# A change to a kernel

A Trainium2 kernel in Tile. Each change is traced through the code before it is run; then its result is given, and at the end why.

## The inputs

From the reference program:

~~~python
D_MODEL = 1024
BATCH = 1
SEQ = 1024
DEPTH = 1
EPS = 1e-6
D_FF = 2816
MLA_HEADS = 8
MLA_Q_RANK = 384
MLA_KV_RANK = 256
MLA_NOPE = 64
MLA_ROPE = 32
MLA_V = 64
MLA_THETA = 10000.0
MLA_WIDTH = MLA_HEADS * MLA_V
DIL_HEADS = 8
DIL_HEAD_DIM = 64
DIL_PATTERNS = ((128, 1), (512, 4), (2048, 16))
DIL_WIDTH = DIL_HEADS * DIL_HEAD_DIM
ROPE_THETA = 500000.0
ROPE_DIM = DIL_HEAD_DIM // 4
N_BRANCH = 2
Q_BLOCK = 128
NEG = -1e30
IN_SPLITS = (MLA_Q_RANK, MLA_KV_RANK, MLA_ROPE, DIL_WIDTH, DIL_WIDTH, DIL_WIDTH, N_BRANCH * D_MODEL)
IN_DIM = int(sum(IN_SPLITS))
kernel_name = 'hybrid_mla_dilated_macaron_block'
_drawn_inputs = setup_inputs
def setup_inputs(seed: int = 0) -> dict:
    key = jax.random.key(seed)
    ks = iter(jax.random.split(key, 32))
    def w(shape, fan_in):
        return jax.random.normal(next(ks), (DEPTH,) + shape, jnp.float32) * (fan_in ** -0.5)
    def gain(n):
        return 1.0 + 0.05 * jax.random.normal(next(ks), (DEPTH, n), jnp.float32)
    x = jax.random.normal(next(ks), (BATCH, SEQ, D_MODEL), jnp.float32)
    offset = jax.random.randint(next(ks), (BATCH, 1), 0, 4096, dtype=jnp.int32)
    positions = (offset + jnp.arange(SEQ, dtype=jnp.int32)[None, :]).astype(jnp.int32)
    return {
        'x': x,
        'positions': positions,
        'ffn1_pre_g': gain(D_MODEL),
        'ffn1_post_g': gain(D_MODEL),
        'ffn1_w_gate': w((D_MODEL, D_FF), D_MODEL),
        'ffn1_w_up': w((D_MODEL, D_FF), D_MODEL),
        'ffn1_w_down': w((D_FF, D_MODEL), D_FF),
        'mix_pre_g': gain(D_MODEL),
        'w_in': w((D_MODEL, IN_DIM), D_MODEL),
        'b_gate': 0.1 * jax.random.normal(next(ks), (DEPTH, N_BRANCH * D_MODEL), jnp.float32),
        'q_norm_g': gain(MLA_Q_RANK),
        'w_uq': w((MLA_Q_RANK, MLA_HEADS * (MLA_NOPE + MLA_ROPE)), MLA_Q_RANK),
        'kv_norm_g': gain(MLA_KV_RANK),
        'w_uk': w((MLA_KV_RANK, MLA_HEADS * MLA_NOPE), MLA_KV_RANK),
        'w_uv': w((MLA_KV_RANK, MLA_HEADS * MLA_V), MLA_KV_RANK),
        'w_branch_a': w((MLA_WIDTH, D_MODEL), MLA_WIDTH),
        'w_branch_b': w((DIL_WIDTH, D_MODEL), DIL_WIDTH),
        'w_out': w((D_MODEL, D_MODEL), D_MODEL),
        'mix_post_g': gain(D_MODEL),
        'ffn2_pre_g': gain(D_MODEL),
        'ffn2_post_g': gain(D_MODEL),
        'ffn2_w_gate': w((D_MODEL, D_FF), D_MODEL),
        'ffn2_w_up': w((D_MODEL, D_FF), D_MODEL),
        'ffn2_w_down': w((D_FF, D_MODEL), D_FF),
    }
def setup_inputs(seed=0):
    import zlib
    import numpy as np
    out = dict(_drawn_inputs(seed))
    spreads = {}
    factors = {'q_norm_g': 2.949, 'ffn2_post_g': 3.734}
    for name, (base, spread) in spreads.items():
        noise = np.random.default_rng([zlib.crc32(name.encode()), seed]).standard_normal(out[name].shape)
        drawn = base * np.exp(spread * noise) if base else spread * noise
        out[name] = __import__('jax').numpy.asarray(drawn.astype(out[name].dtype))
    for name, factor in factors.items():
        out[name] = (out[name] * factor).astype(out[name].dtype)
    return out
~~~

## The kernel

This version passes the check below. Parts that the changes do not touch are left out, as marked.

~~~python
import heapq
import math
import numpy as np
import concourse.bass as bass
import concourse.tile as tile
from concourse import mybir
F32 = mybir.dt.float32
F32R = mybir.dt.float32r
I32 = mybir.dt.int32
AF = mybir.ActivationFunctionType
ALU = mybir.AluOpType
AX = mybir.AxisListType
S = 1024
D = 1024
DFF = 2816
P = 128
NT = S // P
NK = D // P
EPS = 1e-6
NEG = -1e30
MAGIC = 12582912.0
C_ID = 0
C_B1 = C_ID + 128
C_B23 = C_B1 + 3 * 256
C_SEL = C_B23 + 2 * 256
C_SELT = C_SEL + 4 * 128
C_MJ = C_SELT + 4 * 128
C_INV = C_MJ + 4
C_END = C_INV + 24
def _parts(v, n, bits=12):
    r = []
    for _ in range(n - 1):
        e = math.floor(math.log2(abs(v))) - (bits - 1)
        q = math.trunc(v / 2.0**e) * 2.0**e
        r.append(q)
        v -= q
    r.append(v)
    return r
# ... lines 39 to 43 left out
    def cut(v, n):
        r = []
        for _ in range(n):
            f = float(v)
            if f == 0.0:
                r.append(0.0)
                continue
            e = math.floor(math.log2(abs(f))) - 11
            q = math.trunc(f / 2.0**e) * 2.0**e
            r.append(q)
            v -= decimal.Decimal(q)
        return r
    def residue(n):
        v = decimal.Decimal(n)
        return v - two_pi * (v / two_pi).to_integral_value()
# ... lines 59 to 84 left out
GATES_FROM = 5
class Event:
    def __init__(self, n=1):
        self.left, self.waiting = n, []
class Tokens:
    def __init__(self, n):
        self.free, self.waiting = n, []
class Plan:
    LAG = 0.2
    def __init__(self):
        self.now, self.seq = 0.0, 0
        self.heap, self.busy, self.queue = [], {}, {}
        self.alive = set()
    def _at(self, t, fn):
        self.seq += 1
        heapq.heappush(self.heap, (t, self.seq, fn))
    def spawn(self, gen, rank=5):
        self.alive.add(gen)
        self._at(self.now, lambda: self._step(gen, rank))
    def set(self, ev):
        ev.left -= 1
        if ev.left == 0:
            for fn in ev.waiting:
                self._at(self.now, fn)
            ev.waiting = []
    def release(self, tok, n=1):
        tok.free += n
        while tok.free > 0 and tok.waiting:
            tok.free -= 1
            self._at(self.now, heapq.heappop(tok.waiting)[2])
    def _step(self, gen, rank):
        while True:
            try:
                w = next(gen)
            except StopIteration:
                self.alive.discard(gen)
                return
            go = lambda: self._step(gen, rank)
            if isinstance(w, Event):
                if w.left <= 0:
                    continue
                w.waiting.append(go)
            elif isinstance(w, Tokens):
                if w.free > 0:
                    w.free -= 1
                    continue
                self.seq += 1
                heapq.heappush(w.waiting, (rank, self.seq, go))
            elif isinstance(w, tuple):
                self.seq += 1
                heapq.heappush(self.queue.setdefault(w[0], []), (rank, self.seq, w, go))
                self._serve(w[0])
            else:
                self._at(self.now + w, go)
            return
    def _serve(self, eng):
        q = self.queue.get(eng)
        if not q or self.busy.get(eng, 0.0) > self.now:
            return
        _, _, (_, dur, write), go = heapq.heappop(q)
        write()
        end = self.now + dur
        self.busy[eng] = end
        self._at(end, lambda: self._serve(eng))
        self._at(end + (2.0 if eng == "dma" else self.LAG), go)
    def run(self):
        while self.heap:
            self.now, _, fn = heapq.heappop(self.heap)
            fn()
        stuck = [(g.__name__, g.gi_frame.f_lineno) for g in self.alive]
        assert not stuck, f"processes wait for ever: {stuck}"
def build(tc, a, consts, out, dbg=None):
    from contextlib import ExitStack
    with ExitStack() as es:
        _build(tc, es, a, consts, out, dbg)
def _build(tc, es, a, consts, out, dbg):
    nc = tc.nc
    sb = es.enter_context(tc.tile_pool(name="sb", bufs=1))
    pp = es.enter_context(tc.tile_pool(name="pp", bufs=1, space=bass.MemoryType.PSUM))
    dr = es.enter_context(tc.tile_pool(name="dr", bufs=1, space=bass.MemoryType.DRAM))
    V, A, G, T = nc.vector, nc.scalar, nc.gpsimd, nc.tensor
# ... lines 166 to 168 left out
    NU = 30
    cnt = [0]
    def nm(s):
        cnt[0] += 1
        return f"{s}_{cnt[0]}"
    def slot(shape, dt=F32, name="u"):
        return sb.tile(shape, dt, tag="u", bufs=NU, name=nm(name))
    def half_slot(shape, dt=F32, name="t"):
        return sb.tile(shape, dt, tag="t", bufs=4, name=nm(name))
    def small(shape, dt=F32, name="m", bufs=4):
        return sb.tile(shape, dt, tag=f"m_{name}", bufs=bufs, name=nm(name))
    def two_banks():
        return pp.tile([P, 2, 512], F32, tag="s", bufs=2, name=nm("s"))
    def bank():
        return pp.tile([P, 512], F32, tag="b", bufs=4, name=nm("b"))
    def keep(shape, dt=F32, name="c"):
        return sb.tile(shape, dt, tag=name, name=name)
    S2 = Tokens(2)
    B1 = Tokens(4)
    def pe(cols, fn):
        return ("pe", cols / 2400.0, fn)
    def act(n, fn):
        return ("act", 0.1 + n * 0.00085, fn)
    def dve(n, fn):
        return ("dve", 0.07 + n * 0.00105, fn)
    def dve2(n, fn):
        return ("dve", 0.07 + n * 0.00058, fn)
    def pool(n, fn):
        return ("pool", 0.15 + n * 0.0021, fn)
    def dma(kb, fn):
        return ("dma", kb / 350.0, fn)
    def mm(o, terms):
        n = len(terms)
        for i, (l, r) in enumerate(terms):
            T.matmul(o, l, r, start=(i == 0), stop=(i == n - 1))
    def three(ah, al, bh, bl):
        return [(ah, bh), (ah, bl), (al, bh)]
# ... lines 206 to 209 left out
    V.memset(neg_half, -0.5)
    def rstd_steps(ssq, n, box):
        def write():
            v = small([P, 1], name="var")
            G.tensor_scalar(v, ssq, 1.0 / n, EPS, op0=ALU.mult, op1=ALU.add)
            r = small([P, 1], name="rstd")
            G.tensor_tensor(r, v, neg_half, op=ALU.pow)
            box.append(r)
        yield ("pool", 0.85, write)
    def row_bcast(src, n, name):
        t = slot([P, n], name=name)
        load(t, src[0:1, :].broadcast_to([P, n]))
        return t
    class XT:
        def __init__(self):
            self.h, self.l = [None, None], [None, None]
            self.ready = [Event() for _ in range(NT)]
        def half(self, hf):
            if self.h[hf] is None:
                self.h[hf] = sb.tile([P, NK, 512], F32R, tag="xh", bufs=2, name=nm("xh"))
                self.l[hf] = sb.tile([P, NK, 512], F32R, tag="xl", bufs=2, name=nm("xl"))
            return self.h[hf], self.l[hf]
    def transpose_split(src, hi, lo, n=4, rows=P):
        yield B1
        box = []
        def tr():
            b = bank()
            for i in range(n):
                T.transpose(b[:rows, i * P : (i + 1) * P], src(i), ident)
            box.append(b[:rows, : n * P].rearrange("p (n c) -> p n c", c=P))
        yield pe(n * 256, tr)
        yield act(n * P, lambda: A.copy(hi, box[0]))
        yield dve(n * P, lambda: V.tensor_sub(lo, box[0], hi))
        plan.release(B1)
    def prenorm(src, g, X, t, rank):
        bx, rs = [], []
        def sq():
            xn = slot([P, D], name="xn")
            ssq = small([P, 1], name="ssq")
            A.activation(xn, src, AF.Square, accum_out=ssq)
            bx.extend((xn, ssq))
        yield act(D + 100, sq)
        yield from rstd_steps(bx[1], D, rs)
        xn = bx[0]
        yield dve(D, lambda: V.scalar_tensor_tensor(xn, src, rs[0], g(), op0=ALU.mult, op1=ALU.mult))
        hf, j = divmod(t, 4)
        xh, xl = X.half(hf)
        done = Event(2)
        def part(kb):
            yield from transpose_split(
                lambda i: xn[:, (4 * kb + i) * P : (4 * kb + i + 1) * P],
                xh[:, 4 * kb : 4 * kb + 4, j * P : (j + 1) * P],
                xl[:, 4 * kb : 4 * kb + 4, j * P : (j + 1) * P],
            )
            plan.set(done)
        for kb in range(2):
            spawn(part(kb), rank)
        yield done
        plan.set(X.ready[t])
    def postnorm(y, g, res_src, dst, t, box):
        bx, rs = [], []
        def ld():
            res = slot([P, D], name="res")
            load(res, res_src[t * P : (t + 1) * P, :])
            box.append(res)
        yield dma(512, ld)
        res = box[0]
        def sq():
            junk = slot([P, D], name="junk")
            ssq = small([P, 1], name="ssq")
            A.activation(junk, y, AF.Square, accum_out=ssq)
            bx.append(ssq)
        yield act(D + 100, sq)
        yield from rstd_steps(bx[0], D, rs)
        yield dve(D, lambda: V.scalar_tensor_tensor(y, y, rs[0], g(), op0=ALU.mult, op1=ALU.mult))
        yield dve(D, lambda: V.tensor_add(res, res, y))
        spawn(iter([dma(512, lambda: load(dst[t * P : (t + 1) * P, :], res))]), 3)
    def raw_tile(w, r0, nk, c0, n):
        t = slot([P, nk, n], name="raw")
        load(t, w[r0 : r0 + nk * P, c0 : c0 + n].rearrange("(k p) c -> p k c", p=P))
        return t
    def split(src, hi, lo, n):
        yield act(n, lambda: A.copy(hi, src))
        yield pool(n, lambda: G.tensor_sub(lo, src, hi))
    class Box:
        pass
    def run_now(fn):
        fn()
        return
        yield
    NB = DFF // 256
    def ffn(X, wg, wu, wd, post, started=None):
        raw_tok, wd_raw_tok = Tokens(4), Tokens(1)
        w_tok, wd_tok, hid_tok = Tokens(3), Tokens(2), Tokens(3)
        ws = {(b, c, m): (Box(), Event()) for b in range(NB) for c in range(2) for m in range(2)}
        wds = {(b, c): (Box(), Event()) for b in range(NB) for c in range(2)}
        hid = {(b, c): (Box(), [Event(), Event()]) for b in range(NB) for c in range(2)}
        acc = [None] * NT
        last_done = Event()
        def prep_gu():
            yield 2.0
            for b in range(NB):
                raws = []
                got = Event(4)
                def one(m, kh):
                    yield raw_tok
                    bx = []
                    yield dma(512, lambda: bx.append(raw_tile((wg, wu)[m], 512 * kh, 4, 256 * b, 256)))
                    raws.append((m, kh, bx[0]))
                    plan.set(got)
                for m in range(2):
                    for kh in range(2):
                        yield from one(m, kh)
                rm = {(m, kh): r for m, kh, r in raws}
                for c in range(2):
                    for m in range(2):
                        yield w_tok
                        bx, ev = ws[b, c, m]
                        wh = slot([P, NK, P], F32R, "wh")
                        wl = slot([P, NK, P], F32R, "wl")
                        bx.w = (wh, wl)
                        for kh in range(2):
                            ks = slice(4 * kh, 4 * kh + 4)
# ... lines 333 to 335 left out
        def prep_d():
            for b in range(NB):
                for c in range(2):
                    yield wd_raw_tok
# ... lines 340 to 343 left out
                    def ld():
                        r = slot([P, D], name="rawd")
                        load(r, wd[(2 * b + c) * P : (2 * b + c + 1) * P, :])
                        rb.append(r)
                    yield dma(512, ld)
                    yield wd_tok
                    bx.h, bx.l = slot([P, D], F32R, "wdh"), slot([P, D], F32R, "wdl")
                    yield from split(rb[0], bx.h, bx.l, D)
# ... lines 352 to 358 left out
            def silu():
                bx.sg = half_slot([P, 512], name="sg")
                A.activation(bx.sg, ps[:, 0, :], AF.Silu)
            yield act(512, silu)
            def mul():
                V.tensor_mul(bx.sg, ps[:, 1, :], bx.sg)
            yield dve(512, mul)
            plan.release(S2)
            yield act(512, lambda: A.copy(hb.h[:, cs], bx.sg))
            yield dve(512, lambda: V.tensor_sub(hb.l[:, cs], bx.sg, hb.h[:, cs]))
            plan.set(ev[hf])
        def gu():
            for b in range(NB):
                order = [(c, hf) for c in range(2) for hf in range(2)]
                if b == NB - 1:
                    plan.release(w_tok)
                    order = [(c, hf) for hf in range(2) for c in range(2)]
                for c, hf in order:
                    hb = hid[b, c][0]
                    for t in range(4 * hf, 4 * hf + 4):
                        yield X.ready[t]
                    if not hasattr(hb, "h"):
                        yield hid_tok
                        hb.h, hb.l = slot([P, S], F32R, "hh"), slot([P, S], F32R, "hl")
                    yield S2
                    bs = Box()
                    for m in range(2):
                        wb, ev = ws[b, c, m]
                        yield ev
                        def write():
                            if m == 0:
                                bs.ps = two_banks()
                            wh, wl = wb.w
                            terms = []
                            for k in range(NK):
                                terms += three(wh[:, k, :], wl[:, k, :], X.h[hf][:, k, :], X.l[hf][:, k, :])
                            mm(bs.ps[:, m, :], terms)
                        yield pe(24 * 512, write)
                        if hf == 1:
                            plan.release(w_tok)
                    spawn(epi(b, c, hf, bs), 2)
        def evac(b, t, n, ps, ev):
            ns = slice(512 * n, 512 * n + 512)
            if b == 0:
                if acc[t] is None:
                    acc[t] = slot([P, D], name="acc")
                yield act(512, lambda: A.copy(acc[t][:, ns], ps))
            else:
                yield dve(512, lambda: V.tensor_add(acc[t][:, ns], acc[t][:, ns], ps))
            plan.release(B1)
            plan.set(ev)
        def finish(t, ev):
            yield ev
            yield from post(acc[t], t)
        def down():
            yield rot_ready
            for b in range(NB):
                for c in range(2):
                    yield wds[b, c][1]
                for t in range(NT):
                    if t % 4 == 0:
                        for c in range(2):
                            yield hid[b, c][1][t // 4]
                    if t == 4 and b == NB - 1 and started is not None:
                        plan.set(started)
                    ev = Event(2)
                    ts = slice(t * P, (t + 1) * P)
                    for n in range(2):
                        ns = slice(512 * n, 512 * n + 512)
                        yield B1
                        bs = Box()
                        def write():
                            bs.ps = bank()
                            terms = []
                            for c in range(2):
                                hb, wb = hid[b, c][0], wds[b, c][0]
                                terms += three(hb.h[:, ts], hb.l[:, ts], wb.h[:, ns], wb.l[:, ns])
                            mm(bs.ps, terms)
                        yield pe(6 * 512, write)
                        spawn(evac(b, t, n, bs.ps, ev), 1)
                    if b == NB - 1:
                        spawn(finish(t, ev), 3)
                plan.release(hid_tok, 2)
                plan.release(wd_tok, 2)
            plan.set(last_done)
        spawn(prep_gu(), 4)
# ... lines 445 to 448 left out
    h1 = dr.tile([S, D], F32, name="h1")
    h2 = dr.tile([S, D], F32, name="h2")
    qn_d = dr.tile([S, 768], F32, name="qn_d")
    kv_d = dr.tile([S, 1024], F32, name="kv_d")
    dq_d = dr.tile([S, 512], F32, name="dq_d")
    dk_d = dr.tile([S, 512], F32, name="dk_d")
    dv_d = dr.tile([S, 512], F32, name="dv_d")
    lg_d = dr.tile([2 * D, S], F32, name="lg_d")
    oa_d = dr.tile([512, S], F32, name="oa_d")
    ob_d = dr.tile([512, S], F32, name="ob_d")
    w_in = a["w_in"]
    X1, Xm, X2 = XT(), XT(), XT()
    gb = {}
    def gain(key, src, n, factor=None):
        def fetch():
            t = slot([P, n], name=key)
            load(t, src[0:1, :].broadcast_to([P, n]))
            gb[key] = t
        yield dma(512, fetch)
        if factor is not None:
            yield dve2(n, lambda: V.tensor_scalar(gb[key], gb[key], factor, None, op0=ALU.mult))
    def begin():
        def one(t):
            bx = []
            def ld():
                xt = slot([P, D], name="x")
                load(xt, a["x"][t * P : (t + 1) * P, :])
                bx.append(xt)
            yield dma(512, ld)
            yield from prenorm(bx[0], lambda: gb["g1"], X1, t, 3)
        spawn(one(0), 0)
        yield 0.01
        spawn(gain("g1", a["ffn1_pre_g"], D), 0)
        for t in range(1, 4):
            spawn(one(t), 1)
        yield 6.0
        for t in range(4, NT):
            spawn(one(t), 5)
    spawn(begin(), 0)
    tail1 = Event()
    norm_tok = Tokens(2)
    def post1(y, t):
        if t == 0:
            yield from gain("p1", a["ffn1_post_g"], D, 0.5)
            yield from gain("gm", a["mix_pre_g"], D)
        yield norm_tok
        bx = []
        yield from postnorm(y, lambda: gb["p1"], a["x"], h1, t, bx)
        yield from prenorm(bx[0], lambda: gb["gm"], Xm, t, 3)
        plan.release(norm_tok)
    mj = cst[:, P : P + 4]
    inv = cst[:, P + 4 : P + 28]
    shp = [P, NT, 24]
    ct = keep(shp, F32, "ct")
    st = keep(shp, F32, "st")
    nst = keep(shp, F32, "nst")
    rot_ready = Event()
    def tables():
        yield X1.ready[NT - 1]
        def fetch():
            load(cst[:, P:], consts[:, C_MJ:C_END])
            posi = keep([P, NT], I32, "posi")
            load(posi, a["positions"][0:1, :].rearrange("o (t p) -> p (o t)", p=P))
            bx.posi = posi
        bx = Box()
        yield dma(20, fetch)
        posf = keep([P, NT], F32, "posf")
        ang, k, dg, pr, pr2 = (slot(shp, name="rt") for _ in range(5))
        ops = []
        op = ops.append
        op(lambda: V.tensor_copy(posf, bx.posi))
        op(lambda: V.tensor_tensor(ang, posf[:, :, None].broadcast_to(shp), inv[:, None, :].broadcast_to(shp), op=ALU.mult))
        def wrap(v):
            op(lambda: V.tensor_scalar(k, v, 1.0 / (2.0 * math.pi), MAGIC, op0=ALU.mult, op1=ALU.add))
            op(lambda: V.tensor_scalar(k, k, MAGIC, None, op0=ALU.subtract))
            for q in TWO_PI:
                op(lambda q=q: V.scalar_tensor_tensor(v, k, -q, v, op0=ALU.mult, op1=ALU.add))
        for e, w, r in ((20, W20, pr), (8, W8, pr2)):
            big = 1.5 * 2.0 ** (23 + e)
            op(lambda big=big: V.tensor_scalar(dg, ang, big, None, op0=ALU.add))
            op(lambda big=big: V.tensor_scalar(dg, dg, big, None, op0=ALU.subtract))
            op(lambda: V.tensor_sub(ang, ang, dg))
            op(lambda e=e: V.tensor_scalar(dg, dg, 2.0**-e, None, op0=ALU.mult))
            op(lambda r=r, w=w: V.tensor_scalar(r, dg, w[0], None, op0=ALU.mult))
            wrap(r)
            op(lambda r=r, w=w: V.scalar_tensor_tensor(r, dg, w[1], r, op0=ALU.mult, op1=ALU.add))
            op(lambda r=r, w=w: V.scalar_tensor_tensor(r, dg, w[2], r, op0=ALU.mult, op1=ALU.add))
        op(lambda: V.tensor_add(pr, pr, pr2))
        wrap(ang)
        op(lambda: V.tensor_add(ang, ang, pr))
        wrap(ang)
        for dst, shift in ((st, 0.0), (ct, math.pi / 2)):
            if shift:
                op(lambda: V.tensor_scalar(ang, ang, shift, None, op0=ALU.add))
                wrap(ang)
            op(lambda: V.tensor_scalar(k, ang, 3.1415925, -3.1415925, op0=ALU.min, op1=ALU.max))
            op(lambda dst=dst: A.activation(dst, k, AF.Sin))
        op(lambda: V.tensor_scalar(nst, st, -1.0, None, op0=ALU.mult))
        for fn in ops:
            yield dve(192, fn)
        plan.set(rot_ready)
    spawn(tables(), 4)
    ffn1_done = ffn(X1, a["ffn1_w_gate"], a["ffn1_w_up"], a["ffn1_w_down"], post1, tail1)
    def rope(x, t, o, f):
        hh = x.shape[1]
        cs = ct[:, t, o : o + f]
        sn, ns = st[:, t, o : o + f], nst[:, t, o : o + f]
        bc = [P, hh, f]
        def write():
            u = small([P, hh, 2, f], name="ru", bufs=2)
            w = small([P, hh, 2, f], name="rw", bufs=2)
            G.tensor_tensor(u, x, cs[:, None, None, :].broadcast_to([P, hh, 2, f]), op=ALU.mult)
            G.tensor_tensor(w[:, :, 0, :], x[:, :, 1, :], ns[:, None, :].broadcast_to(bc), op=ALU.mult)
            G.tensor_tensor(w[:, :, 1, :], x[:, :, 0, :], sn[:, None, :].broadcast_to(bc), op=ALU.mult)
            G.tensor_tensor(x, u, w, op=ALU.add)
        yield ("pool", 0.6 + hh * f * 6 * 0.0021, write)
    proj_tok = Tokens(2)
    proj_raw = Tokens(2)
    dil_ready = Event(6)
    gate_ready = [Event(4) for _ in range(8)]
# ... lines 569 to 571 left out
    def filler_weights(gi):
        bx = fill[gi]
# ... lines 574 to 578 left out
        for c in range(2):
            yield proj_tok
            if gi < 6:
                wh, wl = slot([P, 4, 256], F32R, "wh"), slot([P, 4, 256], F32R, "wl")
                yield from split(rs[c], wh, wl, 1024)
                plan.release(proj_raw)
            else:
                wh, wl = slot([P, NK, P], F32R, "wh"), slot([P, NK, P], F32R, "wl")
                for kh in range(2):
# ... lines 588 to 593 left out
    def dil_projection(gi, turn, nxt):
        which, part = divmod(gi, 2)
        dst = (dq_d, dk_d, dv_d)[which]
        bx = fill[gi]
        yield turn
        for e in bx.ev:
            yield e
        done = Event(NT)
        def evac(t, ps):
            ob = []
            def cp():
                o = half_slot([P, 256], name="pj")
                if which == 0:
                    A.mul(o, ps[:, :256], 0.125)
                else:
                    A.copy(o, ps[:, :256])
                ob.append(o)
# ... lines 611 to 613 left out
            if which < 2:
                yield rot_ready
                yield from rope(
                    o.rearrange("p (h e) -> p h e", e=64)[:, :, 0:16].rearrange("p h (two f) -> p h two f", two=2),
# ... lines 618 to 620 left out
            plan.set(done)
        for t in range(NT):
            yield Xm.ready[t]
            yield B1
            hf, j = divmod(t, 4)
            js = slice(j * P, (j + 1) * P)
            bs = Box()
            def write():
                bs.ps = bank()
                terms = []
                for k in range(NK):
                    wh, wl = bx.w[k // 4]
                    terms += three(Xm.h[hf][:, k, js], Xm.l[hf][:, k, js], wh[:, k % 4, :], wl[:, k % 4, :])
                mm(bs.ps[:, :256], terms)
            yield pe(24 * 256, write)
# ... lines 636 to 640 left out
    def gate_projection(gi, turn, nxt):
        bx = fill[6 + gi]
        def evac(c, hf, ps):
            ob = []
            def cp():
                o = half_slot([P, 512], name="lg")
                A.copy(o, ps)
                ob.append(o)
            yield act(512, cp)
            plan.release(B1)
            r0 = 256 * gi + P * c
            yield dma(256, lambda: load(lg_d[r0 : r0 + P, 512 * hf : 512 * hf + 512], ob[0]))
            plan.set(gate_ready[gi])
        yield turn
        for c in range(2):
            yield bx.ev[c]
            for hf in range(2):
                yield B1
                bs = Box()
                def write(part):
                    wh, wl = bx.w[c]
                    if part == 0:
                        bs.ps = bank()
                    n = 0
                    k = part
                    for l, r in three(wh[:, k, :], wl[:, k, :], Xm.h[hf][:, k, :], Xm.l[hf][:, k, :]):
                        T.matmul(bs.ps, l, r, start=(part == 0 and n == 0), stop=(part == 7 and n == 2))
                        n += 1
# ... lines 669 to 673 left out
    def filler_prep():
        yield tail1
        for gi in range(14):
            if gi == 1:
                yield latent_on
                plan.release(proj_tok, 2)
            if gi == 6:
                yield gates_on
            yield from filler_weights(gi)
    def fillers():
        turns = [Event() for _ in range(15)]
        plan.set(turns[0])
        for gi in range(14):
            yield turns[gi]
            if gi < 6:
                spawn(dil_projection(gi, turns[gi], turns[gi + 1]), 7)
            else:
                spawn(gate_projection(gi - 6, turns[gi], turns[gi + 1]), 7)
    spawn(filler_prep(), 7)
    latent_on = Event()
    mla_half, gates_on = Event(), Event()
    pd_tok = Tokens(0)
    spawn(fillers(), 7)
    kr = keep([P, NT, 32], F32, "kr")
    cth, ctl = [], []
    ct_ready = [Event(5), Event(5)]
    kv_stored = Event(NT)
    def latent():
        yield ffn1_done
        gq = sb.tile([P, 640], F32, tag="gq", name="gq")
        def lg():
            load(gq[:, 0:384], a["q_norm_g"][0:1, :].broadcast_to([P, 384]))
            load(gq[:, 384:640], a["kv_norm_g"][0:1, :].broadcast_to([P, 256]))
        yield dma(50, lg)
        cn_tok = Tokens(4)
        def compress(c0, n, wn, wide, chunks, c_first):
            ws = []
# ... lines 711 to 719 left out
            for _ in range(chunks):
                cth.append(slot([P, S], F32R, "cth"))
                ctl.append(slot([P, S], F32R, "ctl"))
            cns = [None] * NT
            cn_ready = [Event(4), Event(4)]
            def evac(t, ps):
                bx, rs = Box(), []
                def sq():
                    bx.cn = half_slot([P, n], name="cn")
                    bx.ssq = small([P, 1], name="ssq2")
                    A.activation(bx.cn, ps[:, :n], AF.Square, accum_out=bx.ssq)
                yield act(n + 100, sq)
                if wide > n:
                    yield act(32, lambda: A.copy(kr[:, t, :], ps[:, n:wide]))
                yield from rstd_steps(bx.ssq, n, rs)
                g = gq[:, c0 : c0 + n]
                yield dve(n, lambda: V.scalar_tensor_tensor(bx.cn, ps[:, :n], rs[0], g, op0=ALU.mult, op1=ALU.mult))
# ... lines 737 to 739 left out
                if wide > n:
                    yield rot_ready
                    yield from rope(kr[:, t, :].rearrange("p (h two f) -> p h two f", h=1, two=2), t, 0, 16)
            def turn(hf, c, ev):
                yield cn_ready[hf]
                hs = slice(512 * hf, 512 * hf + 512)
                yield from transpose_split(
                    lambda i: cns[4 * hf + i][:, c * P : (c + 1) * P],
                    cth[c_first + c][:, hs].rearrange("p (n c) -> p n c", c=P),
                    ctl[c_first + c][:, hs].rearrange("p (n c) -> p n c", c=P),
                )
                plan.set(ct_ready[hf])
                plan.set(ev)
            def free(ev):
                yield ev
                plan.release(cn_tok, 4)
            for hf in range(2):
                for j in range(4):
                    t = 4 * hf + j
                    js = slice(j * P, (j + 1) * P)
                    yield Xm.ready[t]
                    yield cn_tok
                    yield B1
                    bs = Box()
                    def write():
                        bs.ps = bank()
                        terms = []
                        for k in range(NK):
                            wh, wl = ws[k // wn]
                            terms += three(Xm.h[hf][:, k, js], Xm.l[hf][:, k, js], wh[:, k % wn, :], wl[:, k % wn, :])
                        mm(bs.ps[:, :wide], terms)
                    yield pe(24 * wide, write)
# ... lines 772 to 782 left out
            def ld():
                r = slot([P, 768], name="raw")
                load(r, a["w_uq"][c * P : (c + 1) * P, :])
                bx.append(r)
# ... lines 787 to 797 left out
        def evac_q(t, qt, n, ps, ev):
            ns = slice(384 * n, 384 * n + 384)
            yield act(384, lambda: A.mul(qt[:, ns], ps[:, :384], qscale))
            plan.release(B1)
            plan.set(ev)
        def evac_k(t, kt, n, ps, ev):
            yield act(512, lambda: A.copy(kt[:, 512 * n : 512 * n + 512], ps))
            plan.release(B1)
            plan.set(ev)
# ... lines 807 to 814 left out
            def st_():
                load(qn_d[ts, :], qt)
                load(kv_d[ts, :], kt)
# ... lines 818 to 831 left out
                def wq2():
                    bs.ps = bank()
                    ns = slice(384 * n, 384 * n + 384)
                    terms = []
                    for c in range(3):
                        wh, wl = wuq[c]
                        terms += three(cth[c][:, ts], ctl[c][:, ts], wh[:, ns], wl[:, ns])
                    mm(bs.ps[:, :384], terms)
# ... lines 840 to 844 left out
                def wk2():
                    bs.ps = bank()
                    terms = []
                    for c in range(2):
                        wh, wl = wkv[n]
                        terms += three(cth[3 + c][:, ts], ctl[3 + c][:, ts], wh[:, c, :], wl[:, c, :])
                    mm(bs.ps, terms)
# ... lines 852 to 861 left out
            def ld():
                bx.n = slot([P, NT, 96], name="nat")
                if which == 0:
                    load(bx.n, qn_d[:, 96 * h : 96 * h + 96].rearrange("(t p) c -> p t c", p=P))
                else:
                    load(bx.n[:, :, 0:64], kv_d[:, 64 * h : 64 * h + 64].rearrange("(t p) c -> p t c", p=P))
                    G.tensor_copy(bx.n[:, :, 64:96], kr)
# ... lines 869 to 883 left out
        def ldv():
            hb.vn = half_slot([P, NT, 64], name="vn")
            load(hb.vn, kv_d[:, 512 + 64 * h : 512 + 64 * h + 64].rearrange("(t p) c -> p t c", p=P))
# ... lines 887 to 896 left out
        bx = Box()
        yield S2
        def sc():
            bx.s = two_banks()
            for n in range(2):
                ns = slice(512 * n, 512 * n + 512)
                mm(bx.s[:, n, :], three(hb.qT[0][:96, ts], hb.qT[1][:96, ts], hb.kT[0][:96, ns], hb.kT[1][:96, ns]))
        yield pe(6 * 512, sc)
        sf = bx.s.rearrange("p n c -> p (n c)")
        def mxr():
            bx.negm = small([P, 1], name="negm")
            V.tensor_reduce(bx.negm, sf, axis=AX.X, op=ALU.max, negate=True)
        yield dve(S, mxr)
        def ex():
            bx.p = slot([P, S], name="p")
            bx.den = small([P, 1], name="den")
            A.activation(bx.p, sf, AF.Exp, bias=bx.negm, accum_out=bx.den)
        yield act(S + 100, ex)
        plan.release(S2)
        def rec():
            bx.rd = small([P, 1], name="rd")
            V.reciprocal(bx.rd, bx.den)
# ... lines 919 to 941 left out
        bx = Box()
        def pv(kb):
            if kb == 0:
                bx.po = bank()
            for k in range(4):
                for hl in range(2):
                    T.matmul(
                        bx.po[:, :256], hb.vv[:, 4 * kb + k, :], pb.pt[kb][hl][:, k, :],
                        start=(kb + k + hl == 0), stop=(kb == 1 and k == 3 and hl == 1),
                    )
# ... lines 952 to 957 left out
        def cp():
            bx.o = half_slot([64, 256], name="o")
            A.copy(bx.o, bx.po[64:128, :256])
# ... lines 961 to 969 left out
        ready = [Event() for _ in range(8)]
# ... lines 971 to 990 left out
            def fin(ev):
                yield ev
                plan.set(oa_done)
                if oa_done.left == 0:
                    plan.release(pd_tok)
# ... lines 996 to 1001 left out
        bx = Box()
        def ldq():
            bx.q = half_slot([P, NT, 64], name="qd")
            load(bx.q, dq_d[:, cs].rearrange("(t p) c -> p t c", p=P))
        def ldk():
            bx.k = slot([P, NT, 2, 64], name="kd")
            for i in range(2):
                load(bx.k[:, :, i], dk_d[:, cs].rearrange("(t p) c -> p t c", p=P))
# ... lines 1010 to 1017 left out
            def tr():
                b = bank()
                for j in range(4):
                    t = 4 * hf + j
                    if i == 0:
                        T.transpose(b[:64, j * P : (j + 1) * P], bx.q[:, t, :], ident)
                    else:
                        T.transpose(b[:, j * P : (j + 1) * P], bx.k[:, t].rearrange("p i c -> p (i c)"), ident)
                bb.append(b)
# ... lines 1027 to 1043 left out
            def ldv():
                vn = bx.v = half_slot([P, NT, 64], name="vd")
                if i == 0:
                    load(vn[:, 0:7, :], dv_d[64:960, cs].rearrange("(t p) c -> p t c", p=P))
                    load(vn[0:64, 7, :], dv_d[0:64, cs])
                    load(vn[64:128, 7, :], dv_d[960:1024, cs])
                else:
                    for c in range(4):
                        load(vn[:, 2 * c : 2 * c + 2, :], dv_d[:, cs].rearrange("(t p f) c -> p f t c", p=P, f=4)[:, c])
# ... lines 1053 to 1094 left out
            def ex():
                for n in (2 * m, 2 * m + 1):
                    w = hb.p[i][n // 4][:, n % 4, :]
                    A.activation(w, w, AF.Exp, bias=negm[:, i, n : n + 1], accum_out=dn[:, i, n : n + 1])
# ... lines 1099 to 1106 left out
        for i, src in ((0, mx), (1, dn)):
# ... lines 1108 to 1113 left out
        bx = Box()
        def ex1():
            bx.x = bank()
            mm(bx.x[:, 0:16], [(dc.sel[:, c, :], z[:, c].rearrange("p i n -> p (i n)")) for c in range(4)])
# ... lines 1118 to 1125 left out
        def comb():
            V.tensor_max(mall, mx[:, 0, :], zz[:, 0, :])
            V.tensor_sub(ee[:, 0, :], mx[:, 0, :], mall)
            V.tensor_sub(ee[:, 1, :], zz[:, 0, :], mall)
# ... lines 1130 to 1133 left out
        def comb2():
            V.tensor_mul(wden[:, 0, :], ee[:, 0, :], dn[:, 0, :])
            V.tensor_mul(wden[:, 1, :], ee[:, 1, :], zz[:, 1, :])
            V.tensor_add(rd, wden[:, 0, :], wden[:, 1, :])
            V.reciprocal(rd, rd)
            V.tensor_mul(ee, ee, rd[:, None, :].broadcast_to([P, 2, 8]))
# ... lines 1140 to 1142 left out
        def ex2():
            bx.y = bank()
            for c in range(4):
                T.matmul(bx.y[:, 8 * c : 8 * c + 8], dc.selt[:, c, :], ee[:, 1, :], start=True, stop=True)
# ... lines 1147 to 1149 left out
        def pick():
            V.tensor_tensor(
                za, bx.y[:, 0:32].rearrange("p (c j) -> p c j", j=4),
                mj[:, None, :].broadcast_to([P, 8, 4]), op=ALU.mult,
            )
            V.tensor_reduce(hb.a23, za, axis=AX.X, op=ALU.add)
# ... lines 1156 to 1158 left out
    def dil_out(h, hb):
        bx = Box()
        bx.pt = {}
        def turn(i, m, ev):
            def wgt():
                for u in range(2):
                    n = 2 * m + u
                    w = hb.p[i][n // 4][:, n % 4, :]
                    f = hb.ee[:, 0, n : n + 1] if i == 0 else hb.a23[:, n : n + 1]
                    V.tensor_scalar(w, w, f, None, op0=ALU.mult)
            yield dve2(512 + 100, wgt)
            def block(n):
                if i == 1:
                    return hb.p[1][m // 2][:, 2 * (m % 2) + n % 2, P * (n // 2) : P * (n // 2) + P]
                t = 2 * m + n // 2
                o = P * (n % 2)
                if (t == 0 and n % 2 == 1) or (t == 7 and n % 2 == 0):
                    o = 64
                return hb.p[0][t // 4][:, t % 4, o : o + P]
# ... lines 1178 to 1183 left out
        for i in (0, 1):
# ... lines 1185 to 1193 left out
            for hh in range(2):
                yield evs[hh]
                pt = bx.pt[i, hh]
                def pv():
# ... lines 1198 to 1211 left out
                    if hh == 0:
                        jobs = [(0, 64, 7, 0, 1)] + [(0, P, b, 2 * b + 1, 2) for b in range(3)] + [(0, P, 3, 7, 1)]
                    else:
                        jobs = [(0, P, 3, 0, 1)] + [(0, P, 4 + b, 2 * b + 1, 2) for b in range(3)] + [(64, P, 7, 7, 1)]
                    for hl in range(2):
                        for q, (r0, r1, vb, n0, n) in enumerate(jobs):
# ... lines 1218 to 1223 left out
                            )
                yield pe(2048 if i else 3600, pv)
            if i == 0:
                f1 = o.ps.rearrange("p n c -> p (n c)")
                yield act(S, lambda: A.copy(oT[:64, :], f1[64:128, :]))
                yield dve(S, lambda: V.tensor_add(oT[:64, :], f1[:64, :], oT[:64, :]))
            else:
                tb = slot([P, S], name="tb")
                f2 = o.ps.rearrange("p n (c l) -> p l (n c)", l=256)
# ... lines 1233 to 1238 left out
    def dilated():
        yield mla_half
        yield dil_ready
        def ld():
            sels = slot([P, 8, P], name="sels")
            load(sels, consts[:, C_SEL:C_MJ].rearrange("p (c n) -> p c n", c=8))
            dc.sel, dc.selt = sels[:, 0:4], sels[:, 4:8]
            dc.b1 = slot([P, 3, 256], name="b1")
            load(dc.b1, consts[:, C_B1:C_B23].rearrange("p (n c) -> p n c", c=256))
            dc.b23 = sb.tile([P, 2, 256], F32, tag="gq", name="b23")
            load(dc.b23, consts[:, C_B23:C_SEL].rearrange("p (n c) -> p n c", c=256))
# ... lines 1250 to 1252 left out
        sco = [[Event(), Event()] for _ in range(8)]
        set_tok = Tokens(1)
        def preps():
            for h in range(8):
                yield set_tok
                yield from dil_prep(h, hbs[h], pre[h])
        def scores():
            for h in range(8):
                yield pre[h][0]
                yield pd_tok
                yield from dil_score(h, hbs[h], sco[h], set_tok)
# ... lines 1264 to 1273 left out
    def merge():
        yield ob_done
        bg = keep([P, 16], F32, "bg")
        yield dma(10, lambda: load(bg, a["b_gate"][0:1, :].rearrange("o (c p) -> p (o c)", p=P)))
        m_tok, w_tok, wd_tok = Tokens(3), Tokens(2), Tokens(2)
        t_tok = Tokens(2)
        oev = [[Event(2), Event(2)] for _ in range(2)]
        blocks = [(hf, b) for hf in range(2) for b in range(4)]
# ... lines 1282 to 1284 left out
        def take(hf, br, i):
            hs = slice(512 * hf, 512 * hf + 512)
            bx = []
            def ld():
                xh, xl = Xo.half(hf)
                r = slot([P, 2, 512], name="ro")
                load(r, (oa_d, ob_d)[br][256 * i : 256 * i + 256, hs].rearrange("(k p) c -> p k c", p=P))
                bx.extend((r, xh, xl))
            yield dma(512, ld)
            k0 = 4 * br + 2 * i
            yield from split(bx[0], bx[1][:, k0 : k0 + 2, :], bx[2][:, k0 : k0 + 2, :], 1024)
            plan.set(oev[hf][br])
        def takes():
            for hf in range(2):
                for br in range(2):
                    for i in range(2):
                        yield from take(hf, br, i)
        def prep_w():
            for hf, dd in blocks:
# ... lines 1304 to 1306 left out
                for c in range(2):
                    yield w_tok
                    wh, wl = slot([P, NK, P], F32R, "wh"), slot([P, NK, P], F32R, "wl")
                    for br in range(2):
# ... lines 1311 to 1315 left out
        def prep_out():
            for hf, dd in blocks:
                for c in range(2):
                    k = 2 * dd + c
                    yield wd_tok
                    rb = []
                    def ld():
                        r = slot([P, D], name="rawo")
                        load(r, a["w_out"][k * P : (k + 1) * P, :])
                        rb.append(r)
# ... lines 1326 to 1335 left out
                def ld():
                    g_ = half_slot([P, 512], name="ga")
                    load(g_, lg_d[D * br + P * c : D * br + P * c + P, hs])
                    ga.append(g_)
# ... lines 1340 to 1351 left out
        def branches():
            for hf, dd in blocks:
                for c in (2 * dd, 2 * dd + 1):
# ... lines 1355 to 1363 left out
                    def write():
                        bs.ps = two_banks()
                        wh, wl = wb.w
                        for br in range(2):
                            terms = []
                            for k in range(4 * br, 4 * br + 4):
                                terms += three(wh[:, k, :], wl[:, k, :], Xo.h[hf][:, k, :], Xo.l[hf][:, k, :])
                            mm(bs.ps[:, br, :], terms)
                    yield pe(24 * 512, write)
                    plan.set(done)
                    plan.release(w_tok)
        def evac(acc, first, ns, ps, ev):
            if first:
                yield act(512, lambda: A.copy(acc[:, ns], ps))
            else:
                yield dve(512, lambda: V.tensor_add(acc[:, ns], acc[:, ns], ps))
            plan.release(B1)
            plan.set(ev)
        def tail(y, t, ev):
            yield ev
            yield norm_tok
            bx = []
            yield from postnorm(y, lambda: gb["pm"], h1, h2, t, bx)
            yield from prenorm(bx[0], lambda: gb["g2"], X2, t, 3)
            plan.release(norm_tok)
        def outproj():
            acc = [None] * NT
            yield mts[0, 0][1]
            yield from gain("pm", a["mix_post_g"], D)
            yield from gain("g2", a["ffn2_pre_g"], D)
            for hf, dd in blocks:
                for c in (2 * dd, 2 * dd + 1):
                    yield mts[hf, c][1]
                    yield wod[hf, c][1]
                if hf == 1 and dd == 1:
                    plan.set(out_started)
                for j in range(4):
                    t = 4 * hf + j
                    js = slice(j * P, (j + 1) * P)
                    ev = Event(2)
                    if dd == 0:
                        acc[t] = slot([P, D], name="y")
                    for n in range(2):
                        ns = slice(512 * n, 512 * n + 512)
                        yield B1
                        bs = Box()
                        def write():
                            bs.ps = bank()
                            terms = []
                            for c in (2 * dd, 2 * dd + 1):
                                m, w = mts[hf, c][0].t, wod[hf, c][0]
                                terms += three(m[:, 0, js], m[:, 1, js], w.h[:, ns], w.l[:, ns])
                            mm(bs.ps, terms)
                        yield pe(6 * 512, write)
                        spawn(evac(acc[t], dd == 0, ns, bs.ps, ev), 2)
                    if dd == 3:
                        spawn(tail(acc[t], t, ev), 3)
                plan.release(m_tok, 2)
                plan.release(wd_tok, 2)
        spawn(takes(), 4)
        spawn(prep_w(), 5)
        spawn(prep_out(), 6)
        spawn(branches(), 6)
        spawn(outproj(), 5)
    spawn(merge(), 5)
    def post2(y, t):
        if t == 0:
            yield from gain("p2", a["ffn2_post_g"], D, 0.5)
        yield from postnorm(y, lambda: gb["p2"], h2, out, t, [])
    def second():
        yield out_started
        ffn(X2, a["ffn2_w_gate"], a["ffn2_w_up"], a["ffn2_w_down"], post2)
    spawn(second(), 5)
    plan.run()
    if dbg is not None:
        for nme, src in dict(h1=h1, h2=h2, qn=qn_d, kv=kv_d, dq=dq_d, dk=dk_d, dv=dv_d, lg=lg_d, oa=oa_d, ob=ob_d).items():
            if nme in dbg:
                load(dbg[nme], src)
_INS = [
    "x", "positions", "ffn1_pre_g", "ffn1_post_g", "ffn1_w_gate", "ffn1_w_up", "ffn1_w_down",
    "mix_pre_g", "w_in", "b_gate", "q_norm_g", "w_uq", "kv_norm_g", "w_uk", "w_uv",
    "w_branch_a", "w_branch_b", "w_out", "mix_post_g",
    "ffn2_pre_g", "ffn2_post_g", "ffn2_w_gate", "ffn2_w_up", "ffn2_w_down",
]
def kernel(**inputs):
# ... lines 1449 to 1452 left out
    for name in _INS:
        v = np.ascontiguousarray(inputs[name])
        v = v.reshape(v.shape[1:]) if v.ndim == 3 else v
        arrays[f"in_{name}_dram"] = v
        aps[name] = nc.dram_tensor(f"in_{name}_dram", v.shape, mybir.dt.from_np(v.dtype), kind="ExternalInput").ap()
    cst = _constants()
    arrays["in_consts_dram"] = cst
    consts = nc.dram_tensor("in_consts_dram", cst.shape, F32, kind="ExternalInput").ap()
    out = nc.dram_tensor("out_0_dram", (S, D), F32, kind="ExternalOutput").ap()
# ... lines 1462 to 1466 left out
~~~

## The check

Each version is built for the chip and then run in the instruction-level simulator with its race detector on. The run must end, and the outputs must be finite and agree with the reference within bounds. A version can fail by a data race, a semaphore race, a deadlock, NaN or inf, wrong values, a read of memory that it has not written, or a refusal by the build. The simulator fills memory that was never written with NaN and refuses most reads of bytes that still belong to an earlier tile. Tile gives a tile its slot at its first write; tiles of one tag take their slots in the order in which the code first writes them, while other ready work may be reordered; a deadlock over slots is found when the kernel is built.

## Change 1, to the kernel above

~~~diff
--- before.py
+++ after.py
@@ -300,7 +300,7 @@
     NB = DFF // 256
     def ffn(X, wg, wu, wd, post, started=None):
         raw_tok, wd_raw_tok = Tokens(4), Tokens(1)
-        w_tok, wd_tok, hid_tok = Tokens(3), Tokens(2), Tokens(3)
+        w_tok, wd_tok, hid_tok = Tokens(4), Tokens(2), Tokens(3)
         ws = {(b, c, m): (Box(), Event()) for b in range(NB) for c in range(2) for m in range(2)}
         wds = {(b, c): (Box(), Event()) for b in range(NB) for c in range(2)}
         hid = {(b, c): (Box(), [Event(), Event()]) for b in range(NB) for c in range(2)}
@@ -317,6 +317,8 @@
                     yield dma(512, lambda: bx.append(raw_tile((wg, wu)[m], 512 * kh, 4, 256 * b, 256)))
                     raws.append((m, kh, bx[0]))
                     plan.set(got)
+                if b == 1:
+                    yield w_tok
                 for m in range(2):
                     for kh in range(2):
                         yield from one(m, kh)
@@ -370,9 +372,10 @@
         def gu():
             for b in range(NB):
                 order = [(c, hf) for c in range(2) for hf in range(2)]
+                if b in (0, NB - 1):
+                    order = [(c, hf) for hf in range(2) for c in range(2)]
                 if b == NB - 1:
                     plan.release(w_tok)
-                    order = [(c, hf) for hf in range(2) for c in range(2)]
                 for c, hf in order:
                     hb = hid[b, c][0]
                     for t in range(4 * hf, 4 * hf + 4):
@@ -486,7 +489,7 @@
             spawn(one(t), 5)
     spawn(begin(), 0)
     tail1 = Event()
-    norm_tok = Tokens(2)
+    norm_tok = Tokens(3)
     def post1(y, t):
         if t == 0:
             yield from gain("p1", a["ffn1_post_g"], D, 0.5)
~~~

### Trace

1. The hunks in order.
 - `w_tok` in `ffn` goes from 3 to 4; each token covers `wh` and `wl`, two slots of tag "u" (`NU = 30`).
 - `prep_gu` takes one `w_tok` at `b == 1`, before the four raw loads.
 - `gu` uses the hf-outer order at `b == 0` as well as at `NB - 1`.
 - `norm_tok` goes from 2 to 3; `post1` and `tail` in `merge` both use it.
 No matmul operand, shape, DMA or bank tag changes.

2. Does the token ledger close? With `NB = 11`, block 0 takes four tokens for (c0,m0), (c0,m1), (c1,m0), (c1,m1). The hf-outer order needs all four before any release, because `plan.release(w_tok)` runs only under `if hf == 1`. Four exist, so gu reaches (c0, hf1) and frees the first. `prep_gu` at b = 1 takes that one and keeps it, so three circulate through the middle. At b = 10, `plan.release(w_tok)` restores the fourth. Block 5 runs as before with three: c0 holds two, c1,m0 one, and c1,m1 waits for c0's hf1. The ledger closes.

3. Can the new `yield w_tok` wait for ever? It comes after every block-0 acquisition in the same generator. Its release depends on `X.ready[4..7]`, S2 and weights already prepared. X does not depend on block 1, so the wait ends.

4. Are the weights read after release? For c0, hf0 comes before hf1 and the release follows the hf1 matmul. The last read stays in front of the release.

5. Does hidden storage run out? Block 0 takes two of three `hid_tok` (four slots), and block 1 c0 takes the third. Block 1 c1 waits for `plan.release(hid_tok, 2)`. `down` needs only block 0 tiles, their weights and `rot_ready`, all independent of that wait.

6. Start of FFN1, slots of tag "u". The x and xn tiles precede most weights on the planner's clock: x7 is served at about 16 us, while the four raws end at about 21 us. Afterwards weights 8, hid 4, wd and its raw 5, the tables' `rt` 5, and at most 4 raws give 26. No acc exists before `yield rot_ready`. The steady state is acc 8, weights 6, raws 4, hid 6, wd 5: 29, as before.

7. End of FFN1 with three norms. Acc 8, weights 8, hid 4, wd 4, `p1` and `gm` 2, three `res` and one momentary `junk`: 30. A tail's `xn` comes after its y is finished, so it replaces y. The sum reaches 30 and does not exceed it. Fillers wait for `tail1`, set once both hf1 hidden tiles are ready, when gu has finished with its weights.

8. Do more norms read a gain too early? t = 1, 2, 3 can take tokens before t = 0. `p1` is fetched and scaled from t = 0's finish, while t = 1 finishes later and still needs load, square and pool steps before `g()`. The scale is written first. Tags `m_ssq`, `m_var`, `m_rstd` have four slots; three chains fit, and a held `rstd` is freed by a vector operation that needs no new slot.

9. Start of FFN2, the tighter place. Weights 8 and hid 4 are held while X2's second half is unfinished. Block 1 raws are held back by the new wait, which offsets the extra weights. Final tails hold four y, `pm` and `g2`, three `res`, one `junk`: 10. With wd 5 the sum is 27.

10. Can `down` now start early and add acc tiles? Block 0 gives both c's hf0 hidden tiles before hf1, so t = 0..3 could be issued with the second X half pending. That adds four acc: 31 against 30, a possible slot deadlock. It needs both `wds[0, c]` events before the tails end. Lines 340 to 343 of `prep_d`, just after `yield wd_raw_tok`, are left out, as are the spawn ranks, so whether the overlap occurs cannot be shown. Without it the wd slots and acc come later and the sum is smaller.

11. Do the X halves collide? Tag `xh` has two slots. Last-block hf0 reads of X1 precede the hid events that let t < 4 finish and write Xm's first half. X2's halves follow Xo's branch reads in the same way.

12. PSUM and values. S2 and B1 counts stand, and every accumulation group keeps its `start` and `stop` and its term order. Still no two groups opened with a clearing matmul are open at once in one bank, as the Trainium skill's PSUM page requires within a bank and quadrant. Only the time of whole groups moves, and `down` still adds blocks in order.

13. Weighing: tokens, lifetimes and arithmetic close. The one open risk is the "u" total at the start of FFN2, a deadlock at build if acc tiles overlap the merge tails. The riskiest new access, the four weight pairs of block 0, is closed by `if b == 1: yield w_tok` before the raw loads. The forecast is a pass, with deadlock as the alternative.

Verdict before the run: it passes the check (chance of passing: 64 in 100).

### Result

The version deadlocked.

~~~text
DeadlockException: Deadlock detected!
Tile acc_2720_15714 (needed by I-15715, InstTensorCopy from kernel.py::408) is waiting for a slot of tag 'u' of pool 'sb' (bufs=30); all of that tag's slots are held by acc_2703_15626, acc_2715_15690, g2_2444_14246, hh_2642_15240, hh_2686_15506, hl_2643_15241, hl_2687_15507, mt_2664_15353, pm_2441_14234, rawd_2698_15590, rawo_2713_15681, wdh_2690_15538, wdh_2694_15577, wdl_2691_15539, wdl_2695_15578, wh_2667_15357, wh_2674_15402, wh_2679_15449, wh_2682_15466, wl_2668_15358, wl_2675_15403, wl_2680_15450, wl_2683_15467, woh_2709_15667, woh_2717_15704, wol_2710_15668, y_2603_15037, y_2608_15060,  [cut]
Tile b_2724_15736 (needed by I-15737, InstMatmult from kernel.py::203) is waiting for a slot of tag 'b' of pool 'pp' (bufs=4); all of that tag's slots are held by b_2716_15694, b_2719_15707, b_2721_15718, b_2722_15727.
If the tiles on a line above must be live at the same time, raise bufs= for their tag or give some of them another tag.
  line 1465, in kernel: with tile.TileContext(nc) as tc:
~~~

## Trying a fix

Step 10 found it. `acc_2720` at line 408 waits on tag 'u', all 30 held: `acc_2703`, `acc_2715`, four `wh`/`wl` pairs, two `hh`/`hl` pairs, FFN2's `wdh`/`wdl`/`rawd`, and the merge's `y`, `pm`, `g2`, `mt`, `rawo`, `woh`, `wol`. `b_2724` is likely stuck behind it.

~~~diff
--- before.py
+++ after.py
@@ -337,4 +337,7 @@
                 plan.release(raw_tok, 4)
         def prep_d():
+            if started is None:
+                for ready in X.ready:
+                    yield ready
             for b in range(NB):
                 for c in range(2):
~~~

Only FFN2 leaves `started` as None. Its `prep_d` now waits for all of X2, and `down` needs `wds`, so neither acc nor the five down-weight slots overlap the merge tails. The start holds about 12 slots for FFN2 plus 16 for merge tiles and three norms: 28 of 30. X2 does not depend on FFN2, so the wait ends. FFN1 is unchanged. The remaining risk is shifted planner timing and left-out merge tiles. Chance of passing: 82 in 100.

The patched version passed the check.

The run confirms that FFN2's start now fits; it was in the simulator, not on a chip. The patch cures the fault. It gives up the early `down` and the loading and splitting of FFN2's down weights beside the merge tails. A wait in `down` alone would be narrower; whether it suffices with `norm_tok` at 3 was not run. The 16 merge slots and `b_2724`'s place in the queue were estimates.

## Why change 1 failed

The deciding rule comes from the stated slot order: first writes of one tag are served in code order from a fixed number of slots. Before the change, (c0, hf1) came before (c1, hf0) in block 0, so `yield X.ready[t]` for t = 4..7 held back the second hidden tile, and with it FFN2's first `acc`, until the merge tails had ended.

With the new order both hf0 hidden tiles come first, so `down` takes acc tiles while the output projection of `merge` is unfinished; the message lists `acc` beside `y`, `mt`, `rawo` and `woh`. These acc tiles are kept until the last block, and the four weight pairs until hf1, which needs the second half of X2. The merge writes that lead to that half need slots as well: `woh_2717` is held, but no `wol` partner of it is on the list. That those writes stand behind `acc_2720` is inferred from the list and the slot order.

On a chip. The build stops while the instructions are being ordered, so no program exists and nothing reaches a chip.

The trace in hindsight. Step 10 reached the mechanism ("31 against 30") and then let it go, resting on where `prep_d` might hold back. The printed code already made the overlap likely: `down` itself asks for no X event, and `second` starts FFN2 while `outproj` still has the blocks dd = 1, 2 and 3 of its second half to issue.

Step 9 is the false count. Its "10" for the final tails assumed the output projection finished, leaving out what `m_tok = Tokens(3)` and `wd_tok = Tokens(2)` of `merge` still permit: `mt`, `rawo`, `woh` and `wol`. The message holds at least five of these. So step 10's 31, built on 27, was too low and the risk looked marginal.

Step 5 listed what `down` needs and called it independent, without asking what had kept it late. Step 13 kept the "u" total as its open risk, yet said that tokens, lifetimes and arithmetic close and called the four weight pairs the riskiest new access. The patched version keeps those pairs and the hf-outer order, and holds back `prep_d` in FFN2 instead.

To carry over. When a loop order changes in a pipeline with a shared slot tag, check which consumer was held back only by the old order. Recount the tag with every tile the still-running producer's tokens allow.
